# A change to a kernel

A Trainium2 kernel in raw Bass. Each change is traced through the code before it is run; then its result is given, and at the end why.

## The inputs

From the reference program:

~~~python
D_MODEL = 1024
BATCH = 1
SEQ = 256
DEPTH = 2
PLE_DIM = 256
N_HEADS = 16
HEAD_DIM = 64
ATT_DIM = N_HEADS * HEAD_DIM
NSA_KV_HEADS = 4
NSA_KV_DIM = NSA_KV_HEADS * HEAD_DIM
CMP_BLOCK = 32
CMP_STRIDE = 16
CMP_HIDDEN = 256
SEL_BLOCK = 64
SEL_TOPN = 16
WINDOW = 512
NSA_Q_BLOCK = 64
NSA_PROJ = ATT_DIM + 6 * NSA_KV_DIM + 3 * N_HEADS
MOBA_KV_HEADS = 4
MOBA_KV_DIM = MOBA_KV_HEADS * HEAD_DIM
MOBA_BLOCK = 256
MOBA_TOPK = 3
MOBA_Q_BLOCK = 16
N_GROUPS = 4
EXPERTS_PER_GROUP = 8
N_EXPERTS = N_GROUPS * EXPERTS_PER_GROUP
TOPK_IN_GROUP = 2
D_EXPERT = 128
NORM_EPS = 1e-6
FORCED_SCORE = 1e9
DEPTH_2 = 4
N_MIXERS = 3
N_SUB = 3
D_FF = 2816
MACARON_W = 0.5
N_A = (DEPTH_2 + 2) // 3
N_B = (DEPTH_2 + 1) // 3
N_C = DEPTH_2 // 3
N_A_VRES = max(N_A - 1, 0)
RW_HEAD = 64
RW_HEADS = D_MODEL // RW_HEAD
RW_DECAY_LORA = max(32, int(round(1.8 * D_MODEL ** 0.5 / 32)) * 32)
RW_AAA_LORA = max(32, int(round(1.8 * D_MODEL ** 0.5 / 32)) * 32)
RW_GN_EPS = 64e-5
MB_GROUPS = 8
def setup_inputs(seed=0):
    out = dict(first_inputs(seed))
    for name, value in second_inputs(seed + 1).items():
        if name != "x":
            out[name + "_2"] = value
    return out
def setup_inputs(seed=0):
    import zlib
    import numpy as np
    out = dict(_drawn_inputs(seed))
    spreads = {}
    factors = {'a_ck_pos': 3.877,
     'k_norm_shared': 2.956,
     'b_q_norm': 2.739,
     'moe_b_expert': 2.916,
     'rw_w1_2': 8.0,
     'rw_w2_2': 8.0,
     'rw_a0_2': 8.0,
     'rw_k_k_2': 4.356,
     'rw_k_a_2': 4.149,
     'rw_ln_w_2': 7.653,
     'rw_ln_b_2': 8.0,
     'rw_v0_2': 8.0,
     'rw_v1_2': 3.424,
     'rw_v2_2': 3.397,
     'mb_conv_b_2': 8.0,
     'mb_D_2': 5.038,
     'mb_norm_g_2': 5.744,
     'sw_q_norm_2': 8.0,
     'sw_k_norm_2': 8.0,
     'sw_sinks_2': 200.0}
    for name, (base, spread) in spreads.items():
        noise = np.random.default_rng([zlib.crc32(name.encode()), seed]).standard_normal(out[name].shape)
        drawn = base * np.exp(spread * noise) if base else spread * noise
        out[name] = jnp.asarray(drawn.astype(out[name].dtype))
    for name, factor in factors.items():
        out[name] = (out[name] * factor).astype(out[name].dtype)
    return out
~~~

## The kernel

This version passes the check below. Parts that the changes do not touch are left out, as marked.

~~~python
from contextlib import ExitStack
import itertools
import numpy as np
import concourse.bass as bass
import concourse.mybir as mybir
from concourse.alu_op_type import AluOpType as ALU
F32 = mybir.dt.float32
FR = mybir.dt.float32r
I32 = mybir.dt.int32
ACT = mybir.ActivationFunctionType
AX = mybir.AxisListType
T = 256
D = 1024
# ... lines 14 to 16 left out
PIECE = 1024
NPIECE = 8
# ... lines 19 to 22 left out
def shape_constants():
# ... lines 24 to 40 left out
    for qb in range(2):
        t = (np.arange(128) + 128 * qb)[:, None, None]
        end = (np.arange(15) * 16 + 31)[None, None, :]
# ... lines 44 to 77 left out
class Layout:
# ... lines 79 to 91 left out
    def fill(self, inputs):
        small = np.zeros((128, self.cols), np.float32)
        for at, rows, cols, fn in self.params:
            a = np.asarray(fn(inputs))
            assert a.shape == (rows, cols), (a.shape, rows, cols)
            small[:rows, at:at + cols] = a
        flat = np.empty((self.size,), np.float32)
        for at, rows, cols, fn in self.chunks:
            a = np.asarray(fn(inputs))
            assert a.shape == (rows, cols), (a.shape, rows, cols)
            flat[at:at + rows * cols] = a.reshape(-1)
        return small, flat
# ... lines 104 to 147 left out
class Signal:
    def __init__(self, sem):
        self.sem, self.count, self.value, self.counted = sem, 0, {}, False
    def up(self, *events, by=1):
        self.count += by
        for event in events:
            self.value[event] = self.count
        return self.sem, by
# ... lines 156 to 158 left out
    def last(self):
        return self.sem, self.count
class Uncounted:
    def then_inc(self, sem, by):
        return self
class Engine:
    def __init__(self, real, identity):
        self.real, self.identity, self.seen = real, identity, {}
    def wait_ge(self, sem, value):
        if self.real is not None and value > self.seen.get(sem.name, 0):
            self.real.wait_ge(sem, value)
            self.seen[sem.name] = value
    def tt(self, out, a, b, op):
        return self.real.tensor_tensor(out, a, b, op) if self.real else Uncounted()
    def ts(self, out, a, s1, s2, op0, op1=None):
        if not self.real:
            return Uncounted()
        if op1 is None:
            return self.real.tensor_scalar(out, a, s1, None, op0)
        return self.real.tensor_scalar(out, a, s1, s2, op0, op1)
    def stt(self, out, a, s, b, op0, op1):
        if not self.real:
            return Uncounted()
        return self.real.scalar_tensor_tensor(out=out, in0=a, scalar=s, in1=b, op0=op0, op1=op1)
# ... lines 183 to 191 left out
    def fill(self, out, value):
        return self.real.memset(out, value) if self.real else Uncounted()
# ... lines 194 to 197 left out
    def act(self, out, a, func, bias=0.0, scale=1.0, accum=None):
        if not self.real:
            return Uncounted()
        return self.real.activation(out, a, func, bias=bias, scale=scale, accum_out=accum)
    def tables(self, name):
        if self.real:
            self.real.preload_act_table_set(name)
    def mm(self, out, l, r, start, stop, skip=False):
        if not self.real:
            return Uncounted()
        return self.real.matmul(out, l, r, start=start, stop=stop, skip_group_check=skip)
# ... lines 209 to 218 left out
        self.at, self.off, self.rows, self.cols, self.dst, self.freed = at, off, rows, cols, dst, []
# ... lines 220 to 222 left out
        self.by, self.old, self.after = by, old, after
# ... lines 224 to 233 left out
        self.st, self.name, self.kt, self.groups = st, name, kt, groups
# ... lines 235 to 239 left out
def build_program(nc, stop=None):
    consts, ccol = shape_constants()
    L = Layout()
# ... lines 243 to 245 left out
    def sb(name, cols, dt=F32, rows=128):
        return ctx.enter_context(nc.sbuf_tensor(name, [rows, cols], dt))
    signals = []
    def signal(name):
        signals.append(Signal(ctx.enter_context(nc.semaphore(name))))
        return signals[-1]
    product, scored, turned, summed, small = (signal(n) for n in ("product", "scored", "turned", "summed", "small"))
    w_hi, x_hi, a_out, a_step = (signal(n) for n in ("w_hi", "x_hi", "a_out", "a_step"))
    w_lo_v, x_lo, v_out, x_new, v_ada, v_step = (
        signal(n) for n in ("w_lo_v", "x_lo", "v_out", "x_new", "v_ada", "v_step"))
    w_lo_g, g_step = signal("w_lo_g"), signal("g_step")
# ... lines 257 to 262 left out
    prm = sb("prm", L.cols)
    cst = sb("cst", NC)
    ones = sb("ones", 256)
    mods = sb("mods", 288)
    cact = sb("cact", 8)
# ... lines 268 to 274 stand in the diff
    dl = sb("dl", 32)
    both_rows, both_cw = sb("both_rows", 32, FR), sb("both_cw", 256, FR)
    WK = 23 * 1024 - 64
    with nc.sbuf_tensor("wk", [128, WK], F32) as region:
        wk = region
    with ExitStack() as other:
        def sc(name, cols, dt):
            return other.enter_context(nc.sbuf_tensor(name, [128, cols], dt))
# ... lines 283 to 287 left out
    with ExitStack() as other:
        other.enter_context(nc.sbuf_tensor("below_hz", [128, 4096], F32))
        hz = other.enter_context(nc.sbuf_tensor("hz", [128, 4096], FR))
# ... lines 291 to 294 left out
    def C(name, rows=128):
        a, n = ccol[name]
        return cst[0:rows, a:a + n]
    def pc(name, i=0, n=1, rows=128):
        return prm[0:rows, pcol[name] + i:pcol[name] + i + n]
    ident = C("ident")
    X3, H3, Q3 = (v3(t, 0, 8, T) for t in (xT, hT, sq))
    Hh, Hl = v3(hx, 0, 8, T), v3(hx, 2048, 8, T)
    Zh, Zl = v3(hz, 0, 8, T), v3(hz, 2048, 8, T)
    Ah, Al = v3(ha, 0, 8, T), v3(ha, 2048, 8, T)
    in_hx = lambda k: (Hh[:, k, :], Hl[:, k, :])
    in_hz = lambda k: (Zh[:, k, :], Zl[:, k, :])
# ... lines 307 to 323 left out
        def take(self, e, key, *freed):
            i = self.ids[self.at % len(self.ids)]
            self.at += 1
            return self.hold(e, i, key, *freed)
# ... lines 328 to 332 left out
    bk = Banks()
    def bank(*key):
        return pb[where.get(key, 0)]
# ... lines 336 to 348 left out
    def piece(raw, c, slot, by, after):
        at = npieces[0]
        npieces[0] += 1
        n = 1
        for d in raw.shape[1:]:
            n *= d
        hi, lo = (wp[:, (2 * slot + j) * PIECE:(2 * slot + j) * PIECE + n] for j in range(2))
        if len(raw.shape) == 3:
            hi, lo = (a.rearrange("p (k n) -> p k n", k=raw.shape[1]) for a in (hi, lo))
        p = Piece(at, raw, hi, lo, c, by, slot_user.get(slot), after)
        slot_user[slot] = p
        c.freed += [({"v": w_lo_v, "g": w_lo_g}[who], ("piece", at)) for who in by]
        return p
    class Weights:
# ... lines 363 to 369 left out
        def one(self, raw, c):
            slot = self.slots[self.n % len(self.slots)]
# ... lines 372 to 403 left out
        def take(self, n):
            early = []
            if len(self.ahead) < n:
                early = self.more(max(n, len(self.slots)) - len(self.ahead))
            out = self.ahead[:n]
            del self.ahead[:n]
            return out, early
        def lin(self, name):
            N, K, _ = self.specs[self.si]
# ... lines 413 to 453 left out
        e.mm(out, w[0], x[0], start, False, skip=True)
        e.mm(out, w[0], x[1], False, False, skip=True)
        return e.mm(out, w[1], x[0], False, stop, skip=True)
    def lin_pe(e, lin, x, ready, freed, behind=lambda m: None):
        for g in lin.groups:
            for n, m in enumerate(g.ms):
                key = (lin.st, lin.name, m)
                ps = bk.take(e, key, (freed, key))
                kk = min(lin.kt, 8)
                for part, p in enumerate(g.pieces):
                    split_ready(e, p)
                    for k in range(kk):
                        c = part * kk + k
                        sig, event = ready(c)
                        e.wait_ge(*sig[event])
                        ins = mm3(e, ps[:, 0:T], [a[:, k, n * 128:(n + 1) * 128] for a in (p.hi, p.lo)], x(c),
                                  c == 0, c == lin.kt - 1)
                    over = [("used", p.at)] if n == len(g.ms) - 1 else []
                    ins.then_inc(*product.up(*over, *([key] if part == len(g.pieces) - 1 else [])))
            for m in g.ms:
                behind(m)
    def squares_dve(e, lin, dst, at=0):
# ... lines 476 to 480 left out
    def squares_act(e, lin, dst, sq3, at=0):
# ... lines 482 to 505 left out
    def gated_dve(e, lin, l):
        for g in lin.groups:
            split_lo_v(e, g.due if g is not lin.groups[-1] else early(lin.st + 1))
            for m in g.ms:
                e.wait_ge(*product[lin.st, lin.name, m])
                e.stt(X3[:, m, :], bank(lin.st, lin.name, m)[:, 0:T], mod(l, 1, 2, m), X3[:, m, :], ALU.mult,
                      ALU.add).then_inc(*x_new.up((lin.st, m), (lin.st, lin.name, m)))
    def newton(e, out, a, b, c, *events):
        e.wait_ge(*v_step.last)
        e.ts(out.bitcast(I32), a.bitcast(I32), -0.5, RSQRT_MAGIC, ALU.mult, ALU.add).then_inc(*v_step.up())
        e.ts(b, a, -0.5, None, ALU.mult).then_inc(*v_step.up())
        for n in range(3):
            e.wait_ge(*v_step.last)
            e.tt(c, out, out, ALU.mult).then_inc(*v_step.up())
            e.wait_ge(*v_step.last)
# ... lines 521 to 526 stand in the diff
            e.wait_ge(*x_new[st - 1, k])
            e.act(Q3[:, k, :], X3[:, k, :], ACT.Square).then_inc(*a_step.up((st, "square", k)))
    def norm_pairs_pool(e, st):
        for k in (1, 3, 5):
            e.wait_ge(*a_step[st, "square", k])
            e.tt(Q3[:, k - 1, :], Q3[:, k - 1, :], Q3[:, k, :], ALU.add).then_inc(*g_step.up((st, "pair", k)))
    def norm_pe(e, st):
        ps = bk.take(e, (st, "mean"), (a_out, (st, "minus half")))
        for k in (0, 2, 4, 6, 7):
            if k < 6:
                e.wait_ge(*g_step[st, "pair", k + 1])
            else:
                e.wait_ge(*a_step[st, "square", k])
# ... lines 540 to 629 left out
        ps = bk.take(e, ("ada", i), (v_ada, ("mods", i)))
# ... lines 631 to 634 left out
    def ada_mods_dve(e, i):
        l, c, _ = ada[i]
# ... lines 637 to 644 left out
        s.st = st
# ... lines 646 to 648 left out
    def plan_glu(st, units, first, unit, slot0, after):
        g = Stage()
        g.st, g.units, g.first, g.pieces, g.split, g.rest, g.ada, g.summed = st, units, first, [], [], [], {}, {}
        slot = itertools.count(slot0)
# ... lines 653 to 659 stand in the diff
            u = len(loaded)
            loaded.append(chunk(128, 3072, lambda I: unit(I, u)))
            g.pieces.append([])
            g.split.append([part_of(u, 0), part_of(u, 1)])
# ... lines 664 to 689 left out
    def glu_pe(e, g, ready, hooks=(), cw=None, middle={}):
        st = g.st
        bk.use([4, 5, 6, 7])
        def products(u):
            key = (st, "glu", u)
            ps = bk.take(e, key, (v_out, key))
            if u == 0:
                pair = g.pieces[u][0:2]
# ... lines 698 to 716 left out
        def spread(u):
# ... lines 718 to 753 left out
        st = g.st
# ... lines 755 to 778 left out
        st = g.st
# ... lines 780 to 785 left out
        def up(u):
            e.wait_ge(*a_out[st, "silu", u])
            e.tt(sg[u % 3], sg[u % 3], bank(st, "glu", u)[:, T:2 * T], ALU.mult).then_inc(*v_out.up((st, "glu", u)))
# ... lines 789 to 820 left out
    def head_sums_pe(e, key, base, sq3, n, count, ready):
        ps = bk.take(e, (key, "sum"), (v_step, (key, "sum")))
        for k in range(count):
            sig, event = ready(k)
            e.wait_ge(*sig[event])
            ins = e.mm(ps[base:base + 16, 0:n], half_select(k), sq3[:, k, :], k == 0, k == count - 1)
        ins.then_inc(*summed.up((key, "sum")))
    def head_var_dve(e, key, base, n, mult, add, op1=ALU.add):
        e.wait_ge(*summed[key, "sum"])
        e.wait_ge(*v_step.last)
        ps = bank(key, "sum")[base:base + 16, 0:n]
        if mult is None:
            e.ts(nv[base:base + 16, 0:n], ps, add, None, op1).then_inc(*v_step.up((key, "sum")))
        else:
            e.ts(nv[base:base + 16, 0:n], ps, mult, add, ALU.mult, op1).then_inc(*v_step.up((key, "sum")))
    def head_spread_pe(e, key, k, rows, base, n, root, freed):
        ps = bk.take(e, (key, "spread", k), freed)
        e.wait_ge(*v_step[root])
        e.mm(ps[:, 0:n], half_spread(k, base), rows, True, True).then_inc(*summed.up((key, "spread", k)))
# ... lines 840 to 844 left out
        def __init__(self, h, q, k, bias, v, sink=None, gate=None, first=True, last=True, extra=(), q_key=None, k_key=None,
                     ready=()):
# ... lines 847 to 916 left out
    def attention_dve(e, st, units, off, bias_ready=None):
# ... lines 918 to 964 left out
    def nsa(st):
        S = stage(st)
# ... lines 967 to 982 left out
        w_out = Weights(st, range(8), (x_lo, (st, "o", 7)),
                        (D, D, lambda I, n0, n1: head_rows_of(np.asarray(I["a_w_out"])[0])[:, n0:n1]), ahead=4)
        l_out = w_out.lin("out")
        qT, kT, vS, vW = v3(wk, 0, 8, T), v3(wk, 2048, 4, T), v3(wk, 3072, 2, T), v3(wk, 3584, 2, T)
        gts = v3(wk, 4096, 2, 48)
        bias = [wk[:, 4192 + h * 384:4192 + (h + 1) * 384] for h in range(16)]
# ... lines 989 to 993 left out
        cs, stats = wk[:, a_off:a_off + 240], wk[:, a_off + 240:a_off + 272]
# ... lines 995 to 1151 left out
        def act(e):
            split_hi(e, w.first)
            norm_act(e, st)
            norm_root_act(e, st)
            scaled_act(e, st, "h", Hh)
            for name in ("ck", "cv"):
                due_hi(e, l_win[name])
            for n in range(2):
                squares_act(e, l_k[n], kT[:, 2 * n:2 * n + 2], ksq[:, 2 * n:2 * n + 2])
            for name in ("ck", "cv"):
                for m in range(2):
                    e.wait_ge(*product[st, name + "1", m])
                    e.act(hid[name][:, m, :], bank(st, name + "1", m)[:, 0:60], ACT.Gelu_apprx_tanh).then_inc(
                        *a_out.up((st, name + "1", m)))
            e.wait_ge(*v_out[st, "kc", 0])
            e.act(csq[:, 0, :], kcT[:, 0, :], ACT.Square).then_inc(*a_step.up((st, "kc", 0)))
            squares_act(e, l_q, qT, Q3)
            tokens_act(e, "gate", gts, 48, ACT.Sigmoid)
            tokens_act(e, "vS", vS, 256, ACT.Copy)
            for qb in range(2):
                if qb == 0:
                    tokens_act(e, "vW", vW, 256, ACT.Copy)
                e.wait_ge(*v_step[st, "cdiff", qb])
                e.act(cs, cs, ACT.Exp).then_inc(*a_step.up((st, "cexp", qb)))
            attention_act(e, st, units, a_off)
            split_hi(e, w_out.first)
            last_hi(e, l_out)
# ... lines 1179 to 1186 left out
        S.pe, S.dve, S.act, S.pool = pe, dve, act, pool
    def grouped(st, slots_in, w_kv, w_q, x_kv, t_kv, x_q, t_q, a_off, w_o, slots_out, early, gains, bias, sinks, bias_ready):
# ... lines 1189 to 1192 left out
        w_out = Weights(st, slots_out, (x_new, (st - 1, 7)), (D, D, lambda I, n0, n1: head_rows_of(w_o(I))[:, n0:n1]),
                        ahead=early, later=(x_lo, (st, "o", 7)))
        l_out = w_out.lin("out")
# ... lines 1196 to 1238 left out
        def act(e):
            squares_act(e, l_k, kT, ksq)
            squares_act(e, l_q, qT, Q3)
            for tb in range(2):
                e.wait_ge(*product[st, "v", tb])
                if tb == 0:
                    e.wait_ge(*summed[(st, "k"), "sum"])
                e.act(vv[:, tb, :], bank(st, "v", tb)[:, 0:256], ACT.Copy).then_inc(*a_out.up((st, "v", tb)))
            split_hi(e, w_out.first)
            attention_act(e, st, units, a_off)
            last_hi(e, l_out)
# ... lines 1250 to 1255 left out
        A.w, A.l_out, A.pe, A.dve, A.act, A.pool = w, l_out, pe, dve, act, pool
        return A
    def moba(st):
        S = stage(st)
        offs = [3072, 3456] + [8192 + h * 384 for h in range(14)]
        bias = [wk[:, o:o + 384] for o in offs]
# ... lines 1262 to 1273 left out
        def act(e):
            norm_act(e, st)
            norm_root_act(e, st)
            scaled_act(e, st, "kv", Hh)
            scaled_act(e, st, "q", Zh)
            A.act(e)
# ... lines 1280 to 1283 left out
        S.pe, S.dve, S.act, S.pool = pe, dve, act, pool
    def swa(st, l):
        S = stage(st)
# ... lines 1287 to 1299 left out
        def act(e):
            norm_act(e, st)
            norm_root_act(e, st)
            adaln_act(e, st, l, 1, Hh)
            A.act(e)
# ... lines 1305 to 1307 left out
        S.pe, S.dve, S.act, S.pool = pe, dve, act, pool
    def moe(st, l, slot0, after):
        S = stage(st)
# ... lines 1311 to 1315 left out
        S.first = G_.split[0]
        o = 0
        def take(n):
            nonlocal o
            o += n
            a = sq[:, o - n:o]
            return a.rearrange("p (b n) -> p b n", b=2)
# ... lines 1323 to 1455 left out
        def act(e):
            e.tables("natural_log_exp_and_others")
            for k in range(KD):
                e.wait_ge(*x_new[st - 1, 7])
                e.act(Hh[:, k, :], X3[:, k, :], ACT.Copy, scale=gain(k)).then_inc(*x_hi.up((st, "h", k)))
            def three_units(silu, high):
                split_hi(e, G_.split[1])
                split_hi(e, G_.split[2])
                norm_root_act(e, st)
                split_hi(e, G_.split[3])
            def choice(silu, high):
                for name, a in (("ge", ge), ("e2", e2)):
                    e.wait_ge(*v_step[st, name])
                    e.act(a, a, ACT.Exp).then_inc(*a_step.up((st, name)))
                split_hi(e, G_.rest)
            def gates(silu, high):
                silu(0)
            def weighed(silu, high):
                e.wait_ge(*v_out[st, "cwT"])
                e.act(both_cw[0:32, :], cwT, ACT.Copy).then_inc(*x_hi.up((st, "cwT")))
                silu(1)
                silu(2)
                for u in range(3):
                    high(u)
                split_hi(e, G_.split[4])
                silu(3)
                high(3)
            glu_act(e, G_, (three_units, choice, gates, weighed), True)
# ... lines 1484 to 1491 left out
        S.pe, S.dve, S.act, S.pool = pe, dve, act, pool
    def ffn(st, l, s, w, slot0, after=None):
        S = stage(st)
# ... lines 1495 to 1499 left out
        S.first = G_.split[0]
# ... lines 1501 to 1513 left out
        def act(e):
            norm_act(e, st)
            norm_root_act(e, st)
            adaln_act(e, st, l, s, Hh)
            glu_act(e, G_)
# ... lines 1519 to 1521 left out
        S.pe, S.dve, S.act, S.pool = pe, dve, act, pool
    def ple(st, l):
        S = stage(st)
# ... lines 1525 to 1528 left out
        S.first = w.first
# ... lines 1530 to 1548 left out
        def act(e):
            norm_act(e, st)
            norm_root_act(e, st)
            scaled_act(e, st, "h", Hh)
            e.act(ph, pT, ACT.Copy).then_inc(*x_hi.up((st, "p")))
            for g in l_gate.groups:
                split_hi(e, g.due)
                for m in g.ms:
                    e.wait_ge(*product[st, "gate", m])
                    e.act(Q3[:, m, :], bank(st, "gate", m)[:, 0:T], ACT.Sigmoid).then_inc(*a_out.up((st, "gate", m)))
            last_hi(e, l_proj)
# ... lines 1560 to 1565 left out
        S.pe, S.dve, S.act, S.pool = pe, dve, act, pool
    def mamba(st, l):
        S = stage(st)
# ... lines 1569 to 1573 left out
        S.first = w.first
        l_conv, l_z = w.lin("conv"), w.lin("z")
        w_out = Weights(st, (4, 5, 6, 7), (x_new, (st - 1, 7)),
                        (D, 2048, lambda I, n0, n1: np.asarray(I["mb_w_out_2"])[0][:, n0:n1]), ahead=2,
                        later=(summed, (st, "squares")))
        l_out = w_out.lin("out")
# ... lines 1580 to 1589 left out
        dst = lambda c: xsT[:, c, :] if c < 16 else (BT if c < 24 else CT)[:, c % 8, :]
# ... lines 1591 to 1780 left out
        def act(e):
# ... lines 1782 to 1790 left out
            for g in l_conv.groups:
                split_hi(e, g.due)
                for c in g.ms:
# ... lines 1794 to 1797 left out
                    e.act(acc[c % 3], xp[c % 3][:, 0:T], ACT.Identity, scale=pc("conv0", c),
                          bias=pc("conv_b", c)).then_inc(*a_step.up((st, "tap", c)))
# ... lines 1800 to 1835 left out
        S.pe, S.dve, S.act, S.pool = pe, dve, act, pool
    def rwkv(st, l, j):
        S = stage(st)
# ... lines 1839 to 1841 left out
        r3, k3, v3_, kk3, a3, lw3, c3 = (v3(wk, offs[n], 8, T) for n in ("r", "k", "v", "kk", "a", "lw", "c"))
# ... lines 1843 to 1845 left out
        dx3, gate3, y3 = c3, H3, r3
        ksq, xg = v3(wk, 19392, 8, T), v3(wk, 21440, 8, T)
        ex3 = [v3(wk, spare + i * 768, 3, T) for i in range(2)]
        kn = bsum[:, :]
# ... lines 1850 to 1853 left out
        S.first = w.first
# ... lines 1855 to 1858 left out
        def second(I):
            out = [I_("rw_w2_2")(I), I_("rw_a2_2")(I)]
            if j:
                v2 = I_("rw_v2_2", 0)(I)
                out.append(np.concatenate([v2, np.zeros_like(v2)], 0))
            return np.concatenate(out, 1)
        def third(I):
            g2 = I_("rw_g2_2")(I)
            return np.concatenate([g2[0:128], np.concatenate([g2[128:160], np.zeros_like(g2[0:96])], 0)], 1)
# ... lines 1868 to 1874 stand in the diff
        second_of = lambda i: c2.dst[:, i * 1024:(i + 1) * 1024]
        sig3, diff3 = v3(wk, 15296, 8, T), v3(wk, 17344, 8, T)
        h_w, h_a, h_v = wk[0:64, base:base + T], rsb[0:64, :], hr[0:32, :]
        h_g = [(128, lo[:, 0, :]), (32, lo[0:32, 1, :])]
        names = ["M16", "M16T", "Mo32", "Mo64", "ArbT", "ArkT", "AakT", "M2", "M2T", "TI", "TT"]
# ... lines 1880 to 1882 left out
        class Memory:
            def __init__(self, at, small_at):
                self.mat = {x: a.rearrange("p (u n) -> p u n", u=4) for x, a in zip(names, at)}
                self.mat["M4"], self.mat["M4T"] = self.mat["M16"], self.mat["M16T"]
                self.B, self.K, self.V, self.W, self.U = (v3(wk, small_at + i * 256, 2, 128) for i in range(5))
                o = small_at + 5 * 256
                self.P, self.Pd = wk[:, o:o + 128], wk[:, o + 128:o + 192]
# ... lines 1890 to 1904 stand in the diff
            norm_pe(e, st)
            lin_pe(e, l_r, in_hx, lambda c: (x_lo, (st, "mix", 0, c)), a_out)
            lin_pe(e, l_k, in_ha, lambda c: (x_lo, (st, "mix", 2, c)), a_out)
            lin_pe(e, l_v, in_hx, lambda c: (x_lo, (st, "mix", 3, c)), a_out)
            head_sums_pe(e, (st, "kn"), 0, ksq, T, 8, lambda k: (a_step, (st, "kk2", k)))
            def lora_in(name, at, rank, src, ready):
                w3 = first_of(at, rank)
                for n, a in enumerate(range(0, rank, 128)):
# ... lines 1913 to 1915 left out
                    for k in range(8):
                        sig, event = ready(k)
# ... lines 1918 to 1939 left out
            def sum_bonus(k):
# ... lines 1941 to 1944 left out
                if k == 7:
                    ins.then_inc(*summed.up((st, "bonus")))
            bk.use([0, 2, 3, 4, 5, 6, 7])
            for m in range(8):
                lora_out("g2", m, [c3_.dst[:, 0:1024], c3_.dst[:, 1024:2048]], c3_, [h for _, h in h_g], (st, "g1", 1))
                head_spread_pe(e, (st, "kn"), m, kn, 0, T, (st, "kn root"), (v_out, (st, "kkn", m)))
                if m > 1:
                    sum_bonus(m - 2)
# ... lines 1953 to 1964 stand in the diff
            return e.stt(dst[:, k, :], dx3[:, k, :], pc(f"mu{j}{m}", k), H3[:, k, :], ALU.mult, ALU.add)
        def split_mix_dve(e, m, lo_):
            for k in range(9):
                if k < 8:
                    mixed(e, m, k, Q3).then_inc(*v_step.up((st, "mix", m, k)))
                if k:
                    e.wait_ge(*x_hi[st, "mix", m, k - 1])
                    e.tt(lo_[:, k - 1, :], Q3[:, k - 1, :], (Ah if m == 2 else Hh)[:, k - 1, :], ALU.subtract).then_inc(
# ... lines 1973 to 1982 left out
        def dve(e):
# ... lines 1984 to 1997 left out
            for g in l_v.groups:
                split_lo_v(e, g.due)
                for m in g.ms:
                    e.wait_ge(*product[st, "v", m])
                    e.wait_ge(*a_out[st, "k", m])
                    e.ts(kk3[:, m, :], k3[:, m, :], pc(f"k_k{j}", m), None, ALU.mult).then_inc(*v_step.up((st, "kk", m)))
                    mixed(e, 1, m, a3).then_inc(*v_step.up((st, "xw", m)))
                    mixed(e, 4, m, lw3).then_inc(*v_step.up((st, "xa", m)))
# ... lines 2006 to 2012 stand in the diff
            if j:
                for m in range(8):
                    e.wait_ge(*a_out[st, "v", m])
                    e.tt(diff3[:, m, :], vfirst[:, m * T:(m + 1) * T], v3_[:, m, :], ALU.subtract).then_inc(*v_step.up())
                    e.wait_ge(*v_step.last)
                    e.wait_ge(*a_out[st, "v2", m])
                    e.tt(diff3[:, m, :], diff3[:, m, :], sig3[:, m, :], ALU.mult).then_inc(*v_step.up((st, "diff", m)))
            for k in range(8):
                e1, e2, e3 = (ex3[k % 2][:, n, :] for n in range(3))
                e.wait_ge(*summed[(st, "kn"), "spread", k])
                e.wait_ge(*v_step[st, "kk", k])
                e.tt(kk3[:, k, :], kk3[:, k, :], bank((st, "kn"), "spread", k)[:, 0:T], ALU.mult).then_inc(
                    *v_out.up((st, "kkn", k)))
                e.wait_ge(*a_out[st, "a2", k])
                e.ts(Q3[:, k, :], a3[:, k, :], -1.0, pc(f"k_a{j}", k), ALU.add, ALU.mult).then_inc(*v_step.up())
                e.wait_ge(*v_step.last)
                e.stt(k3[:, k, :], Q3[:, k, :], 1.0, k3[:, k, :], ALU.add, ALU.mult).then_inc(*v_step.up((st, "kmix", k)))
                e.wait_ge(*v_out[st, "kkn", k])
                e.tt(a3[:, k, :], a3[:, k, :], kk3[:, k, :], ALU.mult).then_inc(*v_step.up((st, "akk", k)))
                e.wait_ge(*v_step[st, "kmix", k])
                e.stt(Q3[:, k, :], r3[:, k, :], pc(f"r_k{j}", k), k3[:, k, :], ALU.mult, ALU.mult).then_inc(
# ... lines 2034 to 2036 left out
                e.copy(dl[:, 4 * k:4 * k + 4], e2.rearrange("p (n c) -> p n c", c=64)[:, :, 63])
                e.wait_ge(*a_step[st, "e1", k])
                e.stt(kk3[:, k, :], kk3[:, k, :], -1.0, e1, ALU.mult, ALU.mult).then_inc(*v_step.up((st, "tile", k)))
# ... lines 2040 to 2059 stand in the diff
            norm_root_act(e, st)
            adaln_act(e, st, l, 1, H3)
            for _ in split_mix_act(e, 0, Hh):
                pass
            for lin, dst, mix in ((l_r, r3, split_mix_act(e, 2, Ah)), (l_k, k3, split_mix_act(e, 3, Hh))):
                for g in lin.groups:
                    split_hi(e, g.due)
                    for m in g.ms:
                        e.wait_ge(*product[st, lin.name, m])
                        e.act(dst[:, m, :], bank(st, lin.name, m)[:, 0:T], ACT.Copy).then_inc(
                            *a_out.up((st, lin.name, m)))
                        next(mix)
                next(mix)
            copied_act(e, l_v, v3_)
# ... lines 2074 to 2079 stand in the diff
            hidden("w1", 0, h_w, 64, ACT.Tanh)
            hidden("a1", 0, h_a, 64, ACT.Copy)
            if j:
                hidden("v1", 0, h_v, 32, ACT.Copy)
            for n, (rows, dst) in enumerate(h_g):
                hidden("g1", n, dst, rows, ACT.Sigmoid)
            for name, dst, bias in (("w2", lw3, f"w0{j}"), ("a2", a3, f"a0{j}")) + ((("v2", sig3, "v01"),) if j else ()):
                for m in range(8):
                    e.wait_ge(*product[st, name, m])
                    e.act(dst[:, m, :], bank(st, name, m)[:, 0:T], ACT.Sigmoid, bias=pc(bias, m)).then_inc(
                        *a_out.up((st, name, m)))
# ... lines 2091 to 2096 stand in the diff
                e1, e2, e3 = (ex3[m % 2][:, n, :] for n in range(3))
                e.wait_ge(*v_step[st, "cum", m])
                if m >= 2:
                    e.wait_ge(*v_step[st, "tile", m - 2])
                    e.wait_ge(*g_step[st, "tile", m - 2])
                e.act(e2, c3[:, m, :], ACT.Exp, scale=-KAPPA).then_inc(*a_step.up((st, "e2", m)))
                e.act(e3, c3[:, m, :], ACT.Exp, scale=KAPPA).then_inc(*a_step.up((st, "e3", m)))
                e.wait_ge(*g_step[st, "cut", m])
# ... lines 2105 to 2115 stand in the diff
            for k in range(8):
                e.wait_ge(*x_hi[st, "h", k])
                e.tt(dx3[:, k, 1:T], H3[:, k, 0:T - 1], H3[:, k, 1:T], ALU.subtract).then_inc(*g_step.up((st, "dx", k)))
# ... lines 2119 to 2121 left out
            if j:
                for m in range(8):
                    e.wait_ge(*v_step[st, "diff", m])
                    e.tt(v3_[:, m, :], v3_[:, m, :], diff3[:, m, :], ALU.add).then_inc(*g_step.up((st, "v", m)))
            for k in range(8):
                e3 = ex3[k % 2][:, 2, :]
                e.wait_ge(*v_step[st, "cum", k])
                e.tt(lw3[:, k, :], c3[:, k, :], lw3[:, k, :], ALU.subtract).then_inc(*g_step.up((st, "cut", k)))
                e.wait_ge(*a_step[st, "e3", k])
                e.wait_ge(*v_step[st, "akk", k])
# ... lines 2132 to 2144 stand in the diff
            fm = lambda x3: (lambda u: x3[64 * uns[u][0]:64 * uns[u][0] + 64, m, uns[u][1] * 128:(uns[u][1] + 1) * 128])
            at_, bt_, kt_, rt_ = fm(kk3), fm(a3), fm(k3), fm(r3)
            def by_head(a, b, name):
                for hp in range(2):
# ... lines 2149 to 2153 left out
                    ins.then_inc(*small.up(key))
# ... lines 2155 to 2233 left out
            py = bk.hold(e, n, (st, m, "y"), (v_out, (st, m, "y")))
# ... lines 2235 to 2238 left out
            for c in range(4):
                hf, c2 = divmod(c, 2)
                rs, cs = slice(64 * c2, 64 * c2 + 64), slice(c * 64, (c + 1) * 64)
                if c:
# ... lines 2243 to 2245 left out
                    e.mm(ps[rs, 0:128], kk3[:, m, cs], mem.P[:, :], True, True).then_inc(*small.up(key))
# ... lines 2247 to 2254 left out
                for hp in range(2):
                    ins = e.mm(ps[rs, hp * 64:(hp + 1) * 64], mat["TT"][:, hp * 2 + hf, rs],
                               mem.W[:, hf, hp * 64:(hp + 1) * 64], True, True)
# ... lines 2258 to 2267 stand in the diff
                    for hp in range(2):
                        hs = slice(64 * hp, 64 * hp + 64)
                        e.mm(ps[hs, 0:64], mem.B[rs, hf, hs], mem.U[rs, hf, hs], True, False, skip=True)
                        ins = e.mm(ps[hs, 0:64], mem.K[rs, hf, hs], mem.V[rs, hf, hs], False, True, skip=True)
                    ins.then_inc(*small.up(key))
# ... lines 2273 to 2276 left out
            e.mm(ps[:, 0:T], C("blk64"), y3[:, m, :], True, True).then_inc(*small.up((st, m, "mean")))
            ps = bk.take(e, (st, m, "b"), (v_out, (st, m, "b")))
            e.wait_ge(*v_out[st, "bonus"])
            e.mm(ps[:, 0:T], half_spread(m), hr[0:16, :], True, True).then_inc(*small.up((st, m, "b")))
        def pair_dve(e, m, n, mem):
            mat = mem.mat
# ... lines 2283 to 2322 left out
            for c in range(4):
                hf, c2 = divmod(c, 2)
                rs = slice(64 * c2, 64 * c2 + 64)
# ... lines 2326 to 2336 left out
                if c < 3:
# ... lines 2338 to 2342 left out
                    for hp in range(2):
                        hs = slice(64 * hp, 64 * hp + 64)
# ... lines 2345 to 2350 left out
                    if c < 2:
                        e.wait_ge(*v_out[key])
                        for hp in range(2):
                            hs = slice(64 * hp, 64 * hp + 64)
# ... lines 2355 to 2365 left out
        def pair_act(e, m, n, mem):
            mat = mem.mat
# ... lines 2368 to 2404 left out
        def pair_pool(e, m, n, mem):
            for _ in range(25):
                yield
            e.wait_ge(*a_step[st, "vb", m])
            e.wait_ge(*a_out[st, "g2", m])
            e.tt(v3_[:, m, :], v3_[:, m, :], gate3[:, m, :], ALU.mult).then_inc(*g_step.up((st, "yb", m)))
            e.wait_ge(*a_step[st, "y2", m])
            e.tt(y3[:, m, :], y3[:, m, :], gate3[:, m, :], ALU.mult).then_inc(*g_step.up((st, "yg", m)))
        S.pe, S.dve, S.act, S.pool = pe, dve, act, pool
    nsa(0)
    moe(1, 0, 0, (x_lo, (0, "o", 7)))
    ple(2, 0)
    moba(3)
    moe(4, 1, 0, (x_lo, (3, "o", 7)))
# ... lines 2419 to 2425 stand in the diff
    ffn(12, 2, 0, 0, 1)
    swa(13, 2)
# ... lines 2428 to 2434 stand in the diff
    d_w = nc.dram_tensor("weights", [L.size], F32, kind="ExternalInput").ap()
    d_o = nc.dram_tensor("xT_out", [128, 2048], F32, kind="ExternalOutput").ap()
    def tensor_program(e):
        e.wait_ge(s_in, 48)
        for s in stages:
            s.pe(e)
    def vector_program(e):
# ... lines 2442 to 2447 stand in the diff
        e.fill(selw[:, :], 0.0).then_inc(*v_step.up())
        e.wait_ge(*v_step.last)
        for k in range(8):
            e.fill(selg[:, k * 9:k * 9 + 1], 1.0).then_inc(*v_step.up())
            e.fill(selw[0:64, k * 16 + 2 * k:k * 16 + 2 * k + 1], 1.0).then_inc(*v_step.up())
            e.fill(selw[64:128, k * 16 + 2 * k + 1:k * 16 + 2 * k + 2], 1.0).then_inc(
# ... lines 2454 to 2456 left out
    def scalar_program(e):
        e.wait_ge(s_in, 48)
        e.act(cact[:, :], pc("c", 0, 8), ACT.Silu).then_inc(*a_step.up("cact"))
# ... lines 2460 to 2486 left out
    bk = Banks()
    with ctx, nc.Block() as block:
        @block.sync
        def _(e):
            sync_program(Engine(e, ident))
        @block.tensor
        def _(e):
            tensor_program(Engine(e, ident))
        @block.vector
        def _(e):
            vector_program(Engine(e, ident))
        @block.scalar
        def _(e):
            scalar_program(Engine(e, ident))
        @block.gpsimd
        def _(e):
# ... lines 2503 to 2505 left out
def kernel(**inputs):
# ... lines 2507 to 2511 left out
    small, flat = L.fill(inputs)
# ... lines 2513 to 2516 left out
~~~

## The check

Each version is built for the chip and then run in the instruction-level simulator with its race detector on. The run must end, and the outputs must be finite and agree with the reference within bounds. A version can fail by a data race, a semaphore race, a deadlock, NaN or inf, wrong values, a read of memory that it has not written, or a refusal by the build. The simulator fills memory that was never written with NaN and refuses most reads of bytes that still belong to an earlier tile. The race detector takes semaphore waits and drains, with what follows from them, as order. Queue order serves between TensorE's matmuls and transposes, except in the row-tile case below; on another engine it does not order a compute instruction's write after an earlier compute instruction's read, whatever the distance. It also counts as data races, when nothing orders them, two engines on one PSUM bank and 32-partition quadrant, reads included; two matmuls from different row tiles of one tiling mode into one bank and quadrant; and two Pool instructions in which different Q7 cores both read or both write the same 16 partitions, the cores being counted from each operand's start partition. A wait on an engine's compute instruction covers its earlier compute instructions. Most reads of SBUF or PSUM bytes last written under another tensor's name are refused, padding included.

## Change 1, to the kernel above

~~~diff
--- before.py
+++ after.py
@@ -268,7 +268,7 @@
     rsb = sb("rsb", 256)
     nv, nm, nt = sb("nv", 256), sb("nm", 256), sb("nt", 256)
     gs = sb("gs", 16)
-    eps = sb("eps", 2)
+    eps = sb("eps", 4)
     ring = sb("ring", NSLOT * SLOT)
     selw, selg = sb("selw", 128), sb("selg", 64)
     hr, bsum = sb("hr", 256, rows=48), sb("bsum", 256, rows=16)
@@ -521,6 +521,20 @@
             e.tt(c, c, b, ALU.mult).then_inc(*v_step.up())
             e.wait_ge(*v_step.last)
             e.stt(out, c, 1.5, out, ALU.add, ALU.mult).then_inc(*v_step.up(*(events if n == 2 else ())))
+    def short_root_act(e, key, out, v, t):
+        e.wait_ge(*v_step[key, "sum"])
+        e.act(t, v, ACT.Ln).then_inc(*a_step.up((key, "log")))
+        e.wait_ge(*a_step[key, "log"])
+        e.act(out, t, ACT.Exp, scale=-0.5).then_inc(*a_step.up((key, "root")))
+    def short_root_dve(e, key, out, v, h, t, event):
+        e.wait_ge(*v_step[key, "sum"])
+        e.ts(h, v, -0.5, None, ALU.mult).then_inc(*v_step.up())
+        e.wait_ge(*a_step[key, "root"])
+        e.tt(t, out, out, ALU.mult).then_inc(*v_step.up())
+        e.wait_ge(*v_step.last)
+        e.tt(t, t, h, ALU.mult).then_inc(*v_step.up())
+        e.wait_ge(*v_step.last)
+        e.stt(out, t, 1.5, out, ALU.add, ALU.mult).then_inc(*v_step.up(event))
     def norm_act(e, st):
         e.tables("natural_log_exp_and_others")
         for k in range(KD):
@@ -653,7 +667,9 @@
         loaded = []
         def part_of(u, j):
             c = loaded[u]
-            p = piece(c.dst[:, j * PIECE:(j + 1) * PIECE], c, next(slot) % NPIECE, ("v", "vg", "g")[j], after)
+            i = next(slot) % NPIECE
+            p = piece(c.dst[:, j * PIECE:(j + 1) * PIECE], c, i, ("v", "vg", "g")[j],
+                      after.get(i) if isinstance(after, dict) else after)
             g.pieces[u].append(p)
             return p
         def fetch():
@@ -1868,7 +1884,7 @@
         c1 = raw_chunk(128, 8 * (64 + 64 + 160 + (32 if j else 0)), first, (product, (st, "g1", 1)))
         c2 = raw_chunk(64, 3072 if j else 2048, second, (product, (st, "v2" if j else "a2", 7)))
         c3_ = raw_chunk(128, 2048, third, (product, (st, "g2", 7)))
-        w_out = Weights(st, (7, 6, 5, 4, 3), (g_step, (st, "yg", 7)),
+        w_out = Weights(st, (6, 7, 3, 4, 5), (small, (st, 7, "mean")),
                         (D, D, lambda I, n0, n1: np.asarray(I["rw_w_o_2"])[j][:, n0:n1]), ahead=4)
         l_out = w_out.lin("out")
         first_of = lambda at, rank: c1.dst[:, 8 * at:8 * (at + rank)].rearrange("p (k n) -> p k n", k=8)
@@ -1890,15 +1906,18 @@
         mems = [Memory([wk[:, base + i * 512:base + (i + 1) * 512] for i in range(11)], base + 11 * 512),
                 Memory([fl[x][:, i * 512:(i + 1) * 512] for x in ("lw", "c") for i in range(4)] +
                        [sq[:, i * 512:(i + 1) * 512] for i in range(3)], spare)]
-        def interleaved(pair):
-            waiting, starts, slots = list(range(8)), [0, 12], [None, None]
-            while waiting or any(slots):
+        def interleaved(pair, tail):
+            waiting, starts, slots, tails = list(range(8)), [0, 12], [None, None], []
+            while waiting or any(slots) or tails:
                 starts[1] -= 1
                 for n in range(2):
                     if slots[n] is None and waiting and starts[n] <= 0:
-                        slots[n] = pair(waiting.pop(0), n, mems[n])
-                    if slots[n] is not None and next(slots[n], "end") == "end":
+                        m = waiting.pop(0)
+                        slots[n] = m, pair(m, n, mems[n])
+                    if slots[n] is not None and next(slots[n][1], "end") == "end":
+                        tails.append(tail(slots[n][0]))
                         slots[n] = None
+                tails = [t for t in tails if next(t, "end") != "end"]
         four = lambda ps: ps[:, :].rearrange("p (u n) -> p u n", u=4)
         two = lambda ps: ps[:, 0:256].rearrange("p (b n) -> p b n", b=2)
         def pe(e):
@@ -1953,12 +1972,9 @@
             sum_bonus(6)
             sum_bonus(7)
             bk.use(range(2, 8))
-            interleaved(lambda m, n, mem: pair_pe(e, m, n, mem))
+            interleaved(lambda m, n, mem: pair_pe(e, m, n, mem), lambda m: tail_pe(e, m))
             bk.use(range(8))
-            head_sums_pe(e, (st, "y"), 0, kk3, T, 8, lambda k: (a_step, (st, "y2", k)))
-            for k in range(8):
-                head_spread_pe(e, (st, "y"), k, hr[0:16, :], 0, T, (st, "y root"), (v_out, (st, "yn", k)))
-            lin_pe(e, l_out, in_hx, lambda c: (x_lo, (st, "o", c)), x_new)
+            lin_pe(e, l_out, in_hz, lambda c: (x_lo, (st, "o", c)), x_new)
         def mixed(e, m, k, dst):
             e.wait_ge(*v_step[st, "dx0", k])
             e.wait_ge(*g_step[st, "dx", k])
@@ -2006,7 +2022,7 @@
             for k in range(8):
                 mixed(e, 5, k, xg).then_inc(*v_step.up((st, "xg", k)))
             head_var_dve(e, (st, "kn"), 0, T, None, 1e-24, ALU.max)
-            newton(e, kn, nv[0:16, :], nm[0:16, :], nt[0:16, :], (st, "kn root"))
+            short_root_dve(e, (st, "kn"), kn, nv[0:16, :], nm[0:16, :], nt[0:16, :], (st, "kn root"))
             for k in range(8):
                 e.wait_ge(*a_out[st, "w2", k])
                 e.scan(c3[:, k, :], C("reset"), lw3[:, k, :]).then_inc(*v_step.up((st, "cum", k)))
@@ -2040,20 +2056,8 @@
             e.wait_ge(*summed[st, "bonus"])
             e.copy(hr[0:16, :], pb[1][0:16, 0:T]).then_inc(*v_out.up((st, "bonus")))
             e.wait_ge(*g_step[st, "tile", 7])
-            interleaved(lambda m, n, mem: pair_dve(e, m, n, mem))
+            interleaved(lambda m, n, mem: pair_dve(e, m, n, mem), lambda m: tail_dve(e, m))
             split_lo_v(e, w_out.first)
-            head_var_dve(e, (st, "y"), 0, T, 1.0 / 64, 64e-5)
-            newton(e, hr[0:16, :], nv[0:16, :], nm[0:16, :], nt[0:16, :], (st, "y root"))
-            for k in range(9):
-                if k < 8:
-                    e.wait_ge(*summed[(st, "y"), "spread", k])
-                    e.wait_ge(*g_step[st, "yg", k])
-                    e.stt(y3[:, k, :], y3[:, k, :], pc(f"ln_w{j}", k), bank((st, "y"), "spread", k)[:, 0:T], ALU.mult,
-                          ALU.mult).then_inc(*v_out.up((st, "yn", k)))
-                if k:
-                    e.wait_ge(*x_hi[st, "o", k - 1])
-                    e.tt(Hl[:, k - 1, :], y3[:, k - 1, :], Hh[:, k - 1, :], ALU.subtract).then_inc(
-                        *x_lo.up((st, "o", k - 1)))
             gated_dve(e, l_out, l)
         def act(e):
             norm_act(e, st)
@@ -2074,6 +2078,7 @@
             for k in range(8):
                 e.wait_ge(*v_step[st, "kk", k])
                 e.act(ksq[:, k, :], kk3[:, k, :], ACT.Square).then_inc(*a_step.up((st, "kk2", k)))
+            short_root_act(e, (st, "kn"), kn, nv[0:16, :], nt[0:16, :])
             def hidden(name, n, dst, rows, func):
                 e.wait_ge(*product[st, name, n])
                 e.act(dst, bank(st, name, n)[0:rows, 0:T], func).then_inc(*a_out.up((st, name, n)))
@@ -2091,6 +2096,7 @@
             if j == 0:
                 e.wait_ge(*a_out[st, "v", 7])
                 e.act(vfirst[:, :], fl["v"], ACT.Copy)
+            e.tables("natural_log_exp_and_others")
             for m in range(8):
                 e.wait_ge(*product[st, "g2", m])
                 e.act(gate3[:, m, :], bank(st, "g2", m)[:, 0:T], ACT.Copy).then_inc(*a_out.up((st, "g2", m)))
@@ -2105,11 +2111,8 @@
                 e.act(e1, lw3[:, m, :], ACT.Exp, scale=-KAPPA).then_inc(*a_step.up((st, "e1", m)))
             e.wait_ge(*g_step[st, "tile", 7])
             e.wait_ge(*v_step[st, "tile", 7])
-            interleaved(lambda m, n, mem: pair_act(e, m, n, mem))
+            interleaved(lambda m, n, mem: pair_act(e, m, n, mem), lambda m: tail_act(e, m))
             split_hi(e, w_out.first)
-            for k in range(8):
-                e.wait_ge(*g_step[st, "y", k])
-                e.act(Hh[:, k, :], y3[:, k, :], ACT.Copy).then_inc(*x_hi.up((st, "o", k)))
             last_hi(e, l_out)
         def pool(e):
             norm_pairs_pool(e, st)
@@ -2132,13 +2135,63 @@
                 e.tt(a3[:, k, :], a3[:, k, :], e3, ALU.mult)
                 e.wait_ge(*v_step[st, "bonus", k])
                 e.tt(k3[:, k, :], k3[:, k, :], e3, ALU.mult).then_inc(*g_step.up((st, "tile", k)))
-            interleaved(lambda m, n, mem: pair_pool(e, m, n, mem))
+            interleaved(lambda m, n, mem: pair_pool(e, m, n, mem), lambda m: tail_pool(e, m))
             split_lo_g(e, w_out.first)
-            for k in range(8):
-                e.wait_ge(*v_out[st, "yn", k])
-                e.wait_ge(*g_step[st, "yb", k])
-                e.tt(y3[:, k, :], y3[:, k, :], v3_[:, k, :], ALU.add).then_inc(*g_step.up((st, "y", k)))
             last_lo_g(e, l_out)
+        def tail_pe(e, m):
+            yield
+            key = (st, m, "square")
+            ps = bk.take(e, key, (a_out, (st, m, "minus half")))
+            e.wait_ge(*a_step[st, "y2", m])
+            e.mm(ps[:, 0:T], C("blk64"), kk3[:, m, :], True, True).then_inc(*small.up(key))
+            for _ in range(5):
+                yield
+        def tail_act(e, m):
+            yield
+            yield
+            e.wait_ge(*small[st, m, "square"])
+            if m:
+                e.wait_ge(*v_out[st, "yn", m - 1])
+            ps = bank(st, m, "square")[:, 0:T]
+            e.act(rsb[:, :], ps, ACT.Ln, bias=eps[:, 2:3], scale=1.0 / 64).then_inc(*a_step.up((st, m, "log")))
+            e.wait_ge(*a_step[st, m, "log"])
+            e.act(nt[:, :], rsb[:, :], ACT.Exp, scale=-0.5).then_inc(*a_step.up((st, m, "root")))
+            e.act(nm[:, :], ps, ACT.Identity, bias=eps[:, 3:4], scale=-0.5 / 64).then_inc(
+                *a_out.up((st, m, "minus half")))
+            yield
+            yield
+            yield
+            e.wait_ge(*g_step[st, "y", m])
+            e.act(Zh[:, m, :], y3[:, m, :], ACT.Copy).then_inc(*x_hi.up((st, "o", m)))
+            yield
+        def tail_dve(e, m):
+            yield
+            yield
+            yield
+            e.wait_ge(*a_step[st, m, "root"])
+            e.tt(rsb[:, :], nt[:, :], nt[:, :], ALU.mult).then_inc(*v_step.up())
+            e.wait_ge(*v_step.last)
+            e.wait_ge(*a_out[st, m, "minus half"])
+            e.tt(rsb[:, :], rsb[:, :], nm[:, :], ALU.mult).then_inc(*v_step.up())
+            e.wait_ge(*v_step.last)
+            e.stt(rsb[:, :], rsb[:, :], 1.5, nt[:, :], ALU.add, ALU.mult).then_inc(*v_step.up((st, m, "scale")))
+            e.wait_ge(*v_step[st, m, "scale"])
+            e.wait_ge(*g_step[st, "yg", m])
+            e.stt(y3[:, m, :], y3[:, m, :], pc(f"ln_w{j}", m), rsb[:, :], ALU.mult, ALU.mult).then_inc(
+                *v_out.up((st, "yn", m)))
+            yield
+            yield
+            yield
+            e.wait_ge(*x_hi[st, "o", m])
+            e.tt(Zl[:, m, :], y3[:, m, :], Zh[:, m, :], ALU.subtract).then_inc(*x_lo.up((st, "o", m)))
+        def tail_pool(e, m):
+            for _ in range(4):
+                yield
+            e.wait_ge(*v_out[st, "yn", m])
+            e.wait_ge(*g_step[st, "yb", m])
+            e.tt(y3[:, m, :], y3[:, m, :], v3_[:, m, :], ALU.add).then_inc(*g_step.up((st, "y", m)))
+            yield
+            yield
         def pair_pe(e, m, n, mem):
             mat = mem.mat
             of = lambda x: (lambda u: mat[x][:, u, :])
@@ -2258,10 +2311,12 @@
                 ins.then_inc(*small.up(key))
                 yield
                 e.wait_ge(*v_out[st, m, "u", c])
-                for hp in range(2):
-                    hs = slice(64 * hp, 64 * hp + 64)
-                    ins = e.mm(py[hs, cs], mem.U[:, hf, hs], mat["ArbT"][:, hp * 2 + hf, rs], False, c == 3, skip=True)
-                ins.then_inc(*small.up((st, m, "y", c)))
+                if c2:
+                    for hp in range(2):
+                        hs = slice(64 * hp, 64 * hp + 64)
+                        ins = e.mm(py[hs, hf * 128:(hf + 1) * 128], mem.U[:, hf, hs], mat["ArbT"][:, hp * 2 + hf, :], False,
+                                   c == 3, skip=True)
+                    ins.then_inc(*small.up((st, m, "y", c)))
                 if c < 3:
                     key = (st, m, "P", c)
                     ps = bk.take(e, key, (v_out, key))
@@ -2419,7 +2474,7 @@
     ple(5, 1)
     ffn(6, 0, 0, 0, 3)
     rwkv(7, 0, 0)
-    ffn(8, 0, 2, 1, 0, (g_step, (7, "y", 7)))
+    ffn(8, 0, 2, 1, 4, {i: (product, (7, "out", 7)) for i in range(3)})
     ffn(9, 1, 0, 0, 2)
     mamba(10, 1)
     ffn(11, 1, 2, 1, 3, (summed, (10, "squares")))
@@ -2428,7 +2483,7 @@
     ffn(14, 2, 2, 1, 1, (x_lo, (13, "o", 7)))
     ffn(15, 3, 0, 0, 3)
     rwkv(16, 3, 1)
-    ffn(17, 3, 2, 1, 0, (g_step, (16, "y", 7)))
+    ffn(17, 3, 2, 1, 4, {i: (product, (16, "out", 7)) for i in range(3)})
     d_x = nc.dram_tensor("xT_in", [128, 2048], F32, kind="ExternalInput").ap()
     d_p = nc.dram_tensor("params", [128, L.cols], F32, kind="ExternalInput").ap()
     d_c = nc.dram_tensor("consts", [128, NC], F32, kind="ExternalInput").ap()
@@ -2442,6 +2497,8 @@
         e.wait_ge(s_in, 48)
         e.fill(ones[:, :], 1.0).then_inc(*v_step.up())
         e.fill(nv[:, :], 1.0).then_inc(*v_step.up())
+        e.fill(eps[:, 2:3], 64e-5).then_inc(*v_step.up())
+        e.fill(eps[:, 3:4], -32e-5).then_inc(*v_step.up())
         e.fill(eps[:, 0:1], 1e-6).then_inc(*v_step.up())
         e.fill(eps[:, 1:2], -0.5e-6).then_inc(*v_step.up("eps"))
         e.fill(selg[:, :], 0.0).then_inc(*v_step.up())
~~~

### Trace

1. Hunks in order.
- `eps` grows from 2 to 4 columns.
- `short_root_act` and `short_root_dve` are new: Ln/Exp seed on ScalarE, one correction on VectorE.
- `plan_glu` takes `after` as a dict keyed by slot.
- rwkv `w_out` moves to slots (6,7,3,4,5), gated by `small` `(st,7,"mean")`.
- `interleaved` gains per-pair tails.
- The PE, DVE, ACT and Pool epilogues move into tails; output goes to `Zh`/`Zl` (`hz`).
- `kn` uses the short root; `e.tables` is added before the gates.
- The y matmul is issued once per half (`if c2:`), 128 columns wide.
- `ffn(8)` and `ffn(17)` start at slot 4, with slots 0..2 waiting for `product` `out 7`.
- Two fills initialise `eps` columns 2 and 3.

2. Is `eps` written before its new reads? `e.fill(eps[:, 2:3], 64e-5)` and `eps[:, 3:4]` precede the fill that carries the "eps" event, all on VectorE. The first reader, `tail_act`, waits for `small[st, m, "square"]`, which is behind many later `v_step` values. The tensor grows by 8 bytes per partition; the full total cannot be formed from the printed lines.

3. The `kn` root. DVE `head_var_dve` writes `nv` and raises `(key,"sum")`. ACT waits for it, writes `nt` (Ln), waits "log", writes `kn` (Exp). DVE meanwhile writes `nm`, then waits "root" before `tt(t, out, out)` overwrites `nt`. That wait covers ACT's reads of `nv` and `nt`. Each later DVE step has `v_step.last` in front. Is there a cycle? ACT now blocks before `hidden`. DVE's "sum" needs `summed` `kn sum`, which needs `a_step` `kk2`, all issued by ACT just above; the `xg` loop in between needs only `dx` values. No edge points to a later ACT instruction. With v the clamped sum of squares and x the seed, the correction is x·(1.5 − 0.5·v·x²): right. Ln of 1e-24 is about -55, and Exp of half that is finite.

4. `interleaved`. A slot now holds `(m, generator)`, which is truthy, so `any(slots)` works. At the end of pair m, its tail is appended and advanced in that same round up to its first yield. Pair 0 starts at round 1, pair 1 at round 12, so tails are about half a pair apart. The loop also runs on `tails`, so pair 7's tail is exhausted on all engines.

5. Trip m = 0 in the tails. PE at round r+1 takes a bank from 2..7, waits `y2 0` and multiplies `blk64` by `kk3[:,0,:]`. ACT at r+2 reads the bank twice and raises "log", "root", "minus half". DVE at r+3 waits "root", builds the scale in `rsb`, waits `yg 0`, writes `y3`, raises `yn 0`. Pool at r+4 adds `v3_` and raises `y 0`. ACT at r+5 writes `Zh`, DVE at r+6 writes `Zl`. Every wait on another engine points to an earlier round, provided that pairs end in matching rounds on the engines. The yield counts of `pair_pe`, `pair_dve` and `pair_act` are left out.

6. Does the shared scratch race between m and m+1? ACT for m > 0 waits `v_out[st,"yn",m-1]` before writing `rsb`, `nt`, `nm`. DVE's last reads of these for m-1 precede `yn m-1`, and a wait covers earlier instructions. DVE overwrites `rsb` only after "root", behind ACT's read of it. At m = 0, the older use `h_a = rsb[0:64, :]` is read by PE before the square matmul, and ACT waits for that matmul. For m = 7 the wait is `yn 6`; same pattern.

7. PSUM in the tail: only PE and then ACT touch the square bank. The next taker waits `a_out` "minus half", raised by ACT's second read. The Trainium skill's PSUM page says that two engines on one bank and quadrant collide; here the semaphores separate them.

8. Arithmetic: `scale=1/64`, bias 64e-5 gives the variance; -0.5/64 with -32e-5 gives its negative half. This matches the removed `head_var_dve(..., 1.0 / 64, 64e-5)` if `blk64` holds ones; its values are left out. The correction applies t·(1.5 − 0.5·v·t²), and the result spans all 128 partitions, which replaces the old spread.

9. What lies under `hz`? `below_hz` reserves 4096 words, so if the region of `wk` is reused `hz` covers words 4096..8191. The seven arrays of 2048 words fill 14336, and `lo` takes 512 more up to `base` 14848: 14848+5632+1472 = 21952, where `ex3` starts, and `ex3` would fill up to 23488 = `WK`. In their listed order r, k, v, kk, `Zh` lies on `v3_` and `Zl` on `kk3`. The `offs` lines are left out. Is the overlap safe? `Zh[:,m,:]` waits `g_step y m`, behind Pool's last read of `v3_[:,m,:]`. `Zl[:,m,:]` follows "root", behind the square matmul's read of `kk3[:,m,:]`. Other pairs read only their own m. On that order the reuse is closed per m.

10. `in_hz` is read by `lin_pe` after `x_lo o c`. Can the next ffn overwrite it? The dict makes slots 0..2 wait `product out 7`, the last PE read. Slots 4..7 and 3 have `w_out` pieces as previous users through `slot_user`. `early` in `gated_dve` needs only the first split, slots 4, 5 and 6 by `part_of(u,0)`, `part_of(u,1)` and `part_of(u,2)`; these do not wait on `out 7`, so no cycle forms.

11. `w_out` gate moved to `small (7,"mean")`. This matmul comes in PE order after pair 7's products; pair 6 started 12 rounds ahead. ACT and DVE splits also stand after `interleaved` in their own programs. The tails' buffers in `wk` are `y3`, `v3_`, `kk3` (`Zh` and `Zl` lie on the last two), and on the layout of step 9 slots 3..7 start above them. The old wait for `yg 7` is thereby not needed for these slots.

12. The y matmul. At c = 1 and 3 it contracts all 128 rows of `U`, both halves written since `v_out u c` has been waited at c-1 and c. Are the off-diagonal blocks of `ArbT` harmless? The removed line already contracted all rows `mem.U[:, hf, hs]` against `[..., rs]`, at c2 = 0 with rows not yet renewed, so both off-diagonal blocks had to be zero. Columns `hf*128` span both chunks; stop still falls at c = 3. Events `y,0` and `y,2` vanish. Their waiters, if any, are in left-out lines; the evacuation needs `y,3`, which stays. A DVE write of `U` for the next chunk follows PE's later product, so it needs no `y` event.

13. Removed blocks carried waits on `yn`, `yb`, `yg`, `x_hi o`; each reappears in a tail. `tail_dve` has operands at partition 0 in SBUF, `rsb` F32 and `Zh` float32r, of the same shapes and mix as the old lines. ACT's bias columns are `[128,1]` pointers, legal.

14. Weighing: no printed line gives a failure. The riskiest access is `Zh` and `Zl` over `wk` bytes while other pairs run; `e.wait_ge(*g_step[st, "y", m])` and the "root" wait close it. What remains open is the unseen yield counts (a deadlock), `blk64` values and a waiter of `y,0`. The forecast is a pass.

Verdict before the run: it passes the check (chance of passing: 75 in 100).

### Result

The version passed the check.

## Why change 1 passed

A near version failed with a data race:

~~~text
RaceCondition: Single-core race (core 0)
READ(nv) without proper synchronization with prior op WRITE(nv) which is DVE instruction #1891, but this READ is only synchronized with DVE instructions through #1890.
Prior Instruction I-35323 : DVE TensorScalarPtr wait:S[v_step]>=541 out=[dt.float32@nv_set:[[256, 16], [1, 256]]] in=[dt.float32@pb1_set:[[512, 16], [1, 256]], 0.000000000000000000000001] op0=AluOpType.max reverse0=False op1=AluOpType.bypass reverse1=False apply_transpose=False is_tensor_scalar_addr=False is_scalar_tensor_tensor=False is_tensor_tensor_scan=False negate_second_output=False  update:S[v_step]++1
[cut]
~~~

From that version to this one:

~~~diff
--- before.py
+++ after.py
@@ -528,4 +528,5 @@
         e.act(out, t, ACT.Exp, scale=-0.5).then_inc(*a_step.up((key, "root")))
     def short_root_dve(e, key, out, v, h, t, event):
+        e.wait_ge(*v_step[key, "sum"])
         e.ts(h, v, -0.5, None, ALU.mult).then_inc(*v_step.up())
         e.wait_ge(*a_step[key, "root"])
~~~

The easiest place to break is the hand-over of `nv` inside VectorE. `head_var_dve` writes it with `e.ts(nv[base:base + 16, 0:n], ps, add, None, op1)` and raises `(key, "sum")`; the very next VectorE instruction, `e.ts(h, v, -0.5, None, ALU.mult)` in `short_root_dve`, reads it. The line that keeps this right is `e.wait_ge(*v_step[key, "sum"])` at the head of `short_root_dve`, the only line by which the near version differs.

The message fits. Its prior write is a DVE `TensorScalarPtr` into `nv` with `op0=AluOpType.max` and 1e-24, that is, the `kn` call `head_var_dve(e, (st, "kn"), 0, T, None, 1e-24, ALU.max)`. The read is ordered only through #1890, one short of #1891. The reader is cut off. It is likely the `e.ts(h, v, ...)` above, because ScalarE's Ln of the same bytes has its own wait on "sum".

The rule comes from the message, and the Trainium skill's VectorE page agrees: the drain between two VectorE ops does not make a same-engine read after write safe. The replaced call of `newton` opened with `e.wait_ge(*v_step.last)`, so replacing it without a new wait removed the old protection. A chip run is not run.

The trace in hindsight. Step 3 decided the root but left its key point unclosed: it never named the wait before VectorE's own first read of `nv`. Its "Each later DVE step has `v_step.last` in front" is true of the two steps after `e.tt(t, out, out, ALU.mult)`, but says nothing of that first read.

Step 12 says "both off-diagonal blocks had to be zero"; for rows 64 to 127 by columns 0 to 63 the removed line does not show it, because `mem.U` is filled with 0.0 at the start of each pair and at c2 = 0 those rows are still zero; the mask `Ui64` on `ArbT` makes that block zero. The other block meets the same `U` rows in old and new code. Step 11 says that pair 6 started 12 rounds ahead; starts at rounds 1 and 12, as in step 4, are 11 rounds apart, which does not change its conclusion.

Steps 9 and 11 rested on a guessed layout, steps 4, 5 and 11 on unseen pair lengths, step 8 on unseen `blk64` values. The pass settles, in the simulator, the doubts over a deadlock, `blk64` and a waiter of `y,0`.

To carry over. When a helper that began with a wait on its engine's latest event is replaced, check that the new helper waits for the preceding write on that same VectorE queue before its first read.
